# A change to a kernel

A Trainium2 kernel in raw Bass. Each change is traced through the code before it is run; then its result is given, and at the end why.

## The inputs

From the reference program:

~~~python
D_MODEL = 1024
BATCH = 1
SEQ = 256
DEPTH = 1
CHUNK = 64
Q_BLOCK = 128
POOL_WINDOWS = (2, 4, 8, 16)
N_POOL_GROUPS = len(POOL_WINDOWS)
POOL_WIDTH = D_MODEL // 2
POOL_GROUP = POOL_WIDTH // N_POOL_GROUPS
N_HEADS = 4
HEAD_DIM = D_MODEL // 16
V_HEAD_DIM = 2 * HEAD_DIM
QK_WIDTH = N_HEADS * 2 * HEAD_DIM
ATTN_WIDTH = N_HEADS * V_HEAD_DIM
ROT_DIM = HEAD_DIM // 4
ROPE_THETA = 500000.0
N_BRANCHES = 2
IN_WIDTH = POOL_WIDTH + 2 * QK_WIDTH + ATTN_WIDTH + N_BRANCHES * D_MODEL
N_EXPERTS = 32
TOP_K = 4
D_EXPERT = D_MODEL
SWIGLU_LIMIT = 7.0
SWIGLU_ALPHA = 1.702
NORM_EPS = 1e-6
kernel_name = "hybrid_pool_diffattn_moe_block"
_drawn_inputs = setup_inputs
def setup_inputs(seed: int = 0) -> dict:
    key = jax.random.key(seed)
    ks = jax.random.split(key, 26)
    f32 = jnp.float32
    nrm = lambda k, shape, sc: jax.random.normal(k, shape, f32) * sc
    L, D, E, F = DEPTH, D_MODEL, N_EXPERTS, D_EXPERT
    return {
        "x": nrm(ks[0], (BATCH, SEQ, D), 1.0),
        "mix_norm_g": 1.0 + nrm(ks[1], (L, D), 0.05),
        "w_in": nrm(ks[2], (L, D, IN_WIDTH), D ** -0.5),
        "b_branch_gate": nrm(ks[3], (L, N_BRANCHES * D), 0.02),
        "pool_w": nrm(ks[4], (L, N_POOL_GROUPS, POOL_GROUP, POOL_GROUP), POOL_GROUP ** -0.5),
        "pool_scale": 1.0 + nrm(ks[5], (L, POOL_WIDTH), 0.1),
        "pool_up": nrm(ks[6], (L, POOL_WIDTH, D), POOL_WIDTH ** -0.5),
        "q_norm_g": 1.0 + nrm(ks[7], (L, HEAD_DIM), 0.05),
        "k_norm_g": 1.0 + nrm(ks[8], (L, HEAD_DIM), 0.05),
        "lambda_q1": nrm(ks[9], (L, HEAD_DIM), 0.1),
        "lambda_k1": nrm(ks[10], (L, HEAD_DIM), 0.1),
        "lambda_q2": nrm(ks[11], (L, HEAD_DIM), 0.1),
        "lambda_k2": nrm(ks[12], (L, HEAD_DIM), 0.1),
        "subln_g": 1.0 + nrm(ks[13], (L, V_HEAD_DIM), 0.05),
        "attn_up": nrm(ks[14], (L, ATTN_WIDTH, D), ATTN_WIDTH ** -0.5),
        "w_out": nrm(ks[15], (L, D, D), D ** -0.5),
        "ffn_norm_g": 1.0 + nrm(ks[16], (L, D), 0.05),
        "router_w": nrm(ks[17], (L, D, E), D ** -0.5),
        "router_b": nrm(ks[18], (L, E), 0.01),
        "exp_w_gate": nrm(ks[19], (L, E, D, F), D ** -0.5),
        "exp_b_gate": nrm(ks[20], (L, E, F), 0.02),
        "exp_w_up": nrm(ks[21], (L, E, D, F), D ** -0.5),
        "exp_b_up": nrm(ks[22], (L, E, F), 0.02),
        "exp_w_down": nrm(ks[23], (L, E, F, D), F ** -0.5),
        "exp_b_down": nrm(ks[24], (L, E, D), 0.02),
    }
def setup_inputs(seed=0):
    import zlib
    import numpy as np
    out = dict(_drawn_inputs(seed))
    spreads = {}
    factors = {'b_branch_gate': 3.16,
     'lambda_k1': 5.419,
     'exp_b_gate': 7.054,
     'exp_b_up': 8.0,
     'exp_b_down': 6.691}
    for name, (base, spread) in spreads.items():
        noise = np.random.default_rng([zlib.crc32(name.encode()), seed]).standard_normal(out[name].shape)
        drawn = base * np.exp(spread * noise) if base else spread * noise
        out[name] = __import__('jax').numpy.asarray(drawn.astype(out[name].dtype))
    for name, factor in factors.items():
        out[name] = (out[name] * factor).astype(out[name].dtype)
    return out
~~~

## The kernel

This version passes the check below. Parts that the changes do not touch are left out, as marked.

~~~python
from contextlib import ExitStack
import numpy as np
import concourse.bass as bass
from concourse import mybir
ALU = mybir.AluOpType
ACT = mybir.ActivationFunctionType
AX = mybir.AxisListType
F32 = mybir.dt.float32
F32R = mybir.dt.float32r
BF16 = mybir.dt.bfloat16
I32 = mybir.dt.int32
P = 128
D = 1024
S = 256
NT = S // P
NC = D // P
HEADS, HD, VD = 4, 64, 128
QK = HEADS * 2 * HD
POOLW = 512
NG = 4
PAD = 16
CHUNK = 64
ROT = HD // 4
E = 32
TOPK = 4
F = 1024
EPS = 1e-6
LIMIT, ALPHA = 7.0, 1.702
LAM_INIT = 0.8 - 0.6
MASKED = -1e30
NEVER = 3e38
HALF = 512
SLOTS = 8
PIECE = NC * HALF
BLOCK = 64
ROUNDS = S // BLOCK
UNROLL = 5
STEPS = E // UNROLL - 1
PIECES_PER_EXPERT = 6
MATRICES = 3
HOLDS = 5
HOLD = 2 * PIECE
ARENA = HOLD + 10896
C_IDENT, C_TRI, C_ONES, C_IOTA, C_INV, C_COS, C_SIN, C_MINUS, C_WIDTH = 0, 128, 256, 384, 448, 512, 528, 544, 545
R_MIXG, R_BGATE, R_PSCALE, R_SUBLN, R_FFNG, R_ROWS = 0, 32, 48, 52, 53, 61
# ... lines 46 to 60 left out
def build(nc, A, consts, out):
    with ExitStack() as ctx:
        def sb(name, shape, dt=F32):
            return ctx.enter_context(nc.sbuf_tensor(name, shape, dt))
        def sem(name):
            return ctx.enter_context(nc.semaphore(name))
        ps = ctx.enter_context(nc.psum_tensor("ps", [P, 8, HALF], F32))
        with ExitStack() as same_place:
            ring_r = [same_place.enter_context(nc.sbuf_tensor(f"ring_r{k}", [P, PIECE], F32R)) for k in range(SLOTS)]
# ... lines 70 to 72 left out
        gain = sb("gain", [P, 2, 4])
        small = sb("small", [P, 256])
        with nc.sbuf_tensor("arena_r", [P, ARENA], F32R) as arena_r:
            pass
        arena = sb("arena", [P, ARENA])
        ident = con[:, C_IDENT:C_IDENT + P]
# ... lines 79 to 81 left out
        def part(n):
            at = taken[0]
            taken[0] += n
            assert taken[0] <= ARENA, taken[0]
            return arena[:, at:at + n]
        def rounded(at, n):
            return arena_r[:, at:at + n]
# ... lines 89 to 121 left out
        xt = part(NT * D).rearrange("p (t d) -> p t d", t=NT)
# ... lines 123 to 128 left out
        def pair(hi, lo, chunks):
            return tuple(rounded(a, chunks * S).rearrange("p (c s) -> p c s", c=chunks) for a in (hi, lo))
# ... lines 131 to 141 left out
        h_in = h_in_flat.rearrange("p (c h s) -> p c h s", c=4, h=2)
# ... lines 143 to 146 left out
        h_got = part(HALF)
# ... lines 148 to 215 left out
        PARAMS = len(params)
# ... lines 217 to 288 left out
        top_ready = sem("top_ready")
        top_exp = sem("top_exp")
        rw_ready = sem("rw_ready")
        x2T_even = sem("x2T_even")
        x2T_odd = sem("x2T_odd")
        x2T_last = sem("x2T_last")
        part_done = sem("part_done")
        part_moved = sem("part_moved")
        counts_ready = sem("counts_ready")
        four_ready = sem("four_ready")
        mask_ready = sem("mask_ready")
        chosen_ready = sem("chosen_ready")
        rank_done = sem("rank_done")
        lam_exp = sem("lam_exp")
        lam_sum = sem("lam_sum")
        rounds_ready = sem("rounds_ready")
        comb_ready = sem("comb_ready")
        comb_T = sem("comb_T")
        pick_ready = sem("pick_ready")
        first_pick = sem("first_pick")
        gathered = sem("gathered")
        h_in_ready = sem("h_in_ready")
        g_ready = sem("g_ready")
        sig_ready = sem("sig_ready")
        act_ready = sem("act_ready")
        pick_T = sem("pick_T")
        pickT_ready = sem("pickT_ready")
        expert_step = sem("expert_step")
        hg_ready = sem("hg_ready")
        h_turned = sem("h_turned")
        act_T = sem("act_T")
        actT_ready = sem("actT_ready")
        y_ready = sem("y_ready")
        bias_in = sem("bias_in")
        bias_hi = sem("bias_hi")
        bias_ready = sem("bias_ready")
        scattered = sem("scattered")
# ... lines 326 to 330 left out
        def whole(w):
            return w.rearrange("(c p) n -> p c n", p=P)
        def cut(w, half):
            return w[:, :, HALF * half:HALF * (half + 1)]
# ... lines 335 to 339 left out
        Q_P, K_P, V_P, U_P, GA_P, PUP_P, GB_P, AUP_P, WO_P = 0, 1, 2, 3, 4, 6, 7, 9, 10
        FRONT = len(front)
        WO_ORDER = [(0, 0), (1, 0), (0, 1), (1, 1)]
        def wo_count(t, half):
            return WO_ORDER.index((t, half)) + 1
        LAND, HIS, H_SLOT = 4, 3, 7
        SPLIT = [K_P, V_P, U_P, GA_P, GA_P + 1, PUP_P, GB_P, GB_P + 1, AUP_P, WO_P, WO_P + 1]
        def hi_slot(n):
            return LAND + SPLIT.index(n) % HIS
        GB1, WO1 = GB_P + 1, WO_P + 1
        ORDER = [GB1 % LAND, H_SLOT, AUP_P % LAND, hi_slot(AUP_P), WO_P % LAND, hi_slot(WO_P), WO1 % LAND, hi_slot(WO1)]
        LEFT_BY = [None, GB1, AUP_P, WO_P, WO1]
        assert sorted(ORDER) == list(range(SLOTS))
        seat = [ORDER.index(k) for k in range(SLOTS)]
        def as_chunks(ap, wide):
            return ap.rearrange("p (c n) -> p c n", c=4 if wide else NC)
        def front_slot(n, wide=False):
            return as_chunks(ring[:, seat[n % LAND], :], wide)
        def split_piece(n):
            return ring_r[seat[hi_slot(n)]][:], ring_r[seat[n % LAND]][:]
        def split_slot(n, wide=False):
            return tuple(as_chunks(ap, wide) for ap in split_piece(n))
        def hold(k):
            if k == 0:
                return hold_front.rearrange("p (h x) -> p h x", h=2)
            return ring[:, 2 * (k - 1):2 * k, :]
        def hold_chunks(k):
            return hold(k).rearrange("p h (c n) -> p h c n", c=4)
        def landings(k):
            return MATRICES * E // HOLDS + (1 if k < MATRICES * E % HOLDS else 0)
        PASS = MATRICES * UNROLL
        PAIR = MATRICES * (E - 2)
        FINE = E - 5
        GATE30, UP30, GATE31, UP31, DOWN30, DOWN31 = range(PAIR, PAIR + 6)
        TAIL = {DOWN30: ((0, 2), (2, 4)), DOWN31: ((0, 2), (2, 3), (3, 4))}
        def halved(n):
            return matrix(n)[1] == 2 or n % PASS == 6 or n >= MATRICES * FINE
        def lowers(k, end):
            return len([n for n in range(k, end, HOLDS) if halved(n) and n not in TAIL])
        def matrix(n):
            if n < PAIR:
                return divmod(n, MATRICES)
            return ((E - 2, 0), (E - 2, 1), (E - 1, 0), (E - 1, 1), (E - 2, 2), (E - 1, 2))[n - PAIR]
        h_split = tuple(ring_r[seat[H_SLOT]][:, NC * S * i:NC * S * (i + 1)].rearrange("p (c s) -> p c s", c=NC)
                        for i in range(2))
        PARTS = 4
        def lo_count(n, q):
            return PARTS * SPLIT.index(n) + q + 1
        def quarter(ap, q):
            return ap[:, PIECE // PARTS * q:PIECE // PARTS * (q + 1)]
        units = [(t, h) for t in range(NT) for h in range(HEADS)]
        STEPS_ATT = len(units) + 2
# ... lines 392 to 396 left out
        def strip_bank(s):
            return ps[:, strip_no[s] % 2, :]
        def strip_wait(eng, s):
            eng.wait_ge(strip_done, strip_no[s] + 1)
        def strip_release(ins, s):
            ins.then_inc(strip_free[strip_no[s] % 2], 1)
        def strip_read(eng, s):
            eng.wait_ge(strip_free[strip_no[s] % 2], strip_no[s] // 2 + 1)
        def front_piece_free(eng, n):
            last = {Q_P: ("qkv", 1), K_P: ("qkv", 3), V_P: ("qkv", 5), U_P: ("u", 3), GA_P: ("gate", 3),
                    GA_P + 1: ("gate", 7), PUP_P: ("pup", NC - 1), GB_P: ("gate", 11), GB_P + 1: ("gate", 15),
                    AUP_P: ("aup", NC - 1)}
            if n in last:
                strip_wait(eng, last[n])
            else:
                eng.wait_ge(wo_done, wo_count(1, n - WO_P))
        @block.sync
        def _(sp):
            def load_matrix(r, base, n):
# ... lines 416 to 419 left out
                if not at_start:
                    first_half, both_halves = 2 * (n - HOLDS) + 1, 2 * (n - HOLDS) + 2
                    sp.wait_ge(piece_done, of_round + (first_half if halved(n) else both_halves))
                elif not isinstance(r, int):
                    sp.wait_ge(piece_done, r * (E * PIECES_PER_EXPERT))
# ... lines 425 to 443 left out
                for signal, (c0, c1) in zip(tail_before if n == DOWN30 else tail_last, TAIL[n]):
                    sp.dma_start(hold(k)[:, 1, D * c0:D * c1], src[:, 1, D * c0:D * c1]).then_inc(signal, 16)
            def load_round(r):
                for n in range(HOLDS, PASS):
                    load_matrix(r, 0, n)
                with sp.Fori(1, STEPS) as step:
                    for n in range(PASS):
                        load_matrix(r, step * UNROLL, n)
                for n in range(PASS * STEPS, MATRICES * E):
                    load_matrix(r, 0, n)
            sp.dma_start(xt[:, 0, :], A["x"][0, 0:P, :]).then_inc(x_in[0], 16)
            r0, src = rows[0]
            sp.dma_start(prow[r0:r0 + src.shape[0], :], src).then_inc(mix_in, 16)
            sp.dma_start(xt[:, 1, :], A["x"][0, P:S, :]).then_inc(x_in[1], 16)
            for q in range(3):
                sp.dma_start(front_slot(Q_P)[:, 2 * q:2 * q + 2, :], front[Q_P][:, 2 * q:2 * q + 2, :]).then_inc(q_in[q], 16)
            sp.dma_start(front_slot(Q_P)[:, 6:8, :], front[Q_P][:, 6:8, :]).then_inc(slot_in[Q_P % LAND], 16)
            for n, src in enumerate(front):
# ... lines 462 to 466 left out
                if n >= LAND:
                    front_piece_free(sp, n - LAND)
                sp.dma_start(front_slot(n, wide=src.shape[1] == 4), src).then_inc(slot_in[n % LAND], 16)
                if n == PUP_P + LAND:
                    for k, name in enumerate(("exp_b_gate", "exp_b_up", "exp_b_down")):
# ... lines 472 to 498 left out
        def _(pe):
            mm, tr = nc.tensor.matmul, nc.tensor.transpose
            ALL = slice(None)
            def piece_wait(n):
                pe.wait_ge(slot_in[n % LAND], 16 * (n // LAND + 1))
            def split_wait(n, q):
                pe.wait_ge(w_hi, PARTS * SPLIT.index(n) + q + 1)
                pe.wait_ge(w_lo, lo_count(n, q))
            def mm3(dst, a, b, start, stop):
                mm(dst, a[0], b[1], start=start, stop=False)
                mm(dst, a[1], b[0], start=False, stop=False)
                return mm(dst, a[0], b[0], start=False, stop=stop)
            def both(ops, *at):
                return tuple(ap[at] for ap in ops)
            def strip_start(s):
                n = strip_no[s]
                if n >= 2:
                    pe.wait_ge(strip_free[n % 2], n // 2)
# ... lines 517 to 529 left out
            def spread_norm():
                pe.wait_ge(rows_in, 16 * 4)
                tr(ps[:, 1, R_BGATE:R_ROWS], prow[R_BGATE:R_ROWS, :],
                   ident[R_BGATE:R_ROWS, R_BGATE:R_ROWS]).then_inc(cols_T, 1)
                pe.wait_ge(diag_ready, NT)
                for k in range(NT):
                    last = mm(ps[:, 7, P * k:P * (k + 1)], ones_f, diag[:, k, :], start=True, stop=True)
                last.then_inc(spread, 1)
            def q_wait(q):
                if q < 3:
                    pe.wait_ge(q_in[q], 16)
                else:
                    piece_wait(Q_P)
# ... lines 543 to 574 left out
            def by_channel(s, piece, cc):
                strip_start(s)
                columns = slice(P * cc, P * (cc + 1))
                dst = strip_bank(s)[:, 0:S]
                for c in range(NC):
                    if cc == 0 and c % 2 == 0:
                        split_wait(piece, c // 2)
                    last = mm3(dst, both(split_slot(piece), ALL, c, columns), both(h_split, ALL, c),
                               start=(c == 0), stop=(c == NC - 1))
                last.then_inc(strip_done, 1)
            def u_strip(g):
                by_channel(("u", g), U_P, g)
            def gate_strip(c):
                by_channel(("gate", c), (GA_P if c < NC else GB_P) + (c % NC) // 4, c % 4)
            def group_maps():
                pe.wait_ge(par_in, 16 * PARAMS)
                pe.wait_ge(pooled, NG)
                for i in range(2):
                    s = ("group", i)
                    strip_start(s)
                    for g in range(2):
                        last = mm(strip_bank(s)[:, S * g:S * (g + 1)], poolw[:, 2 * i + g, :], pT[:, 2 * i + g, :],
                                  start=True, stop=True)
                    last.then_inc(strip_done, 1)
# ... lines 599 to 644 left out
            def up(kind, piece, src):
                for m in range(NC):
                    strip_start((kind, m))
                    for k in range(4):
                        if m == 0:
                            split_wait(piece, k)
                        last = mm3(strip_bank((kind, m))[:, 0:S],
                                   both(split_slot(piece, wide=True), ALL, k, slice(P * m, P * (m + 1))),
                                   both(src, ALL, k), start=(k == 0), stop=(k == 3))
                    last.then_inc(strip_done, 1)
# ... lines 655 to 670 left out
            def early_logits():
                pe.wait_ge(rw_ready, 1)
                pe.wait_ge(x2T_even, 2)
                for c in range(4):
                    last = mm(ps[E * c:E * (c + 1), 4, 0:S], rw[:, c, :], x2T[:, c, :], start=True, stop=True)
                last.then_inc(part_done, 1)
            def project(t, half):
                for m in range(NC):
                    if t == 0 and half == 0:
                        pe.wait_ge(m_hi, m + 1)
                        pe.wait_ge(m_lo, m + 1)
                    if t == 0 and m % 2 == 0:
                        split_wait(WO_P + half, m // 2)
                    if t == 1 and half == 1 and m == 5:
                        early_logits()
                    last = mm3(ps[:, 4 + 2 * t + half, :], both(m_split, ALL, m, slice(P * t, P * (t + 1))),
                               both(split_slot(WO_P + half), ALL, m), start=(m == 0), stop=(m == NC - 1))
                last.then_inc(wo_done, 1)
            def turn_half(t, q):
                pe.wait_ge(x2_ready, wo_count(t, q))
                for c in range(4):
                    last = tr(ps[:, 2 * t + q, P * c:P * (c + 1)],
                              xt[:, t, P * (4 * q + c):P * (4 * q + c + 1)], ident)
                last.then_inc(x2_T, 1)
            def token_logits(t, q):
                for c in range(4 * q, 4 * q + 4):
                    last = mm(ps[:, 5 + t, 0:E], x2T[:, c, P * t:P * (t + 1)], rw[:, c, :],
                              start=False, stop=(c == NC - 1))
                return last
            def keep_clock(n, bank):
                pe.wait_ge(bias_ready, 1)
                for _ in range(n):
                    mm(ps[:, bank, :], bias_rows[:, 0, 0:P], bias_rows[:, 1, :], start=True, stop=True)
            def start_from_residual(t, half):
                mm(ps[:, 2 * t + half, :], ident, xt[:, t, HALF * half:HALF * (half + 1)], start=True, stop=True)
            project(0, 0)
            project(1, 0)
            turn_half(0, 0)
            project(0, 1)
            turn_half(1, 0)
            project(1, 1)
            turn_half(0, 1)
            pe.wait_ge(part_moved, 1)
            for t in range(NT):
                mm(ps[:, 5 + t, 0:E], part_logit[:, P * t:P * (t + 1)], four_rows, start=True, stop=False)
            turn_half(1, 1)
            pe.wait_ge(x2T_odd, 1)
            token_logits(0, 1).then_inc(logit_first, 1)
            keep_clock(1, 4)
            pe.wait_ge(x2T_last, 1)
            token_logits(1, 1).then_inc(logit_done, 1)
            start_from_residual(0, 0)
            start_from_residual(0, 1)
# ... lines 724 to 727 left out
            mm(ps[:, 5, E:2 * E], ones, chosen[:, 0, :], start=True, stop=False)
            mm(ps[:, 5, E:2 * E], tri, chosen[:, 1, :], start=False, stop=True).then_inc(rank_done, 1)
            for t in range(NT):
                last = mm(ps[0:1, 7, 0:E], ones[:, 0:1], chosen[:, t, :], start=(t == 0), stop=(t == NT - 1))
            last.then_inc(rank_done, 1)
            start_from_residual(1, 0)
            def gather():
                for t in range(NT):
                    for half in range(2):
                        last = mm(ps[BLOCK * half:BLOCK * (half + 1), 6, :], pick[:, t, :],
                                  h2[:, t, HALF * half:HALF * (half + 1)], start=(t == 0), stop=(t == NT - 1))
                last.then_inc(gathered, 1)
            def turn(bank, src):
                for c in range(4):
                    last = tr(ps[:, bank, P * c:P * (c + 1)], src[:, P * c:P * (c + 1)], ident)
                return last
            def scatter(y, weights, signal=None):
                for t in range(NT):
                    for half in range(2):
                        rows = slice(BLOCK * half, BLOCK * (half + 1))
                        last = mm(ps[:, 2 * t + half, :], weights[rows, P * t:P * (t + 1)], y[rows, :],
                                  start=False, stop=True, skip_group_check=True)
                        if signal:
                            last.then_inc(signal, 1)
            def product(r, step, n, bank, src, between=None, fresh=False):
                at = n % HOLDS
                for half in range(2):
                    if half == 1 and between:
                        between()
                    if half == 0:
                        pe.wait_ge(matrix_in[at], r * (16 * landings(at)) + step * (16 * PASS // HOLDS)
                                   + 16 * (n // HOLDS + 1))
                    elif halved(n) and n not in TAIL:
                        pe.wait_ge(lower_in[at], r * (16 * lowers(at, MATRICES * E)) + step * (16 * lowers(at, PASS))
                                   + 16 * lowers(at, n + 1))
                    for c in range(4):
                        if half == 1 and n in TAIL:
                            for landed, (c0, _c1) in zip(tail_before if n == DOWN30 else tail_last, TAIL[n]):
                                if c == c0:
                                    pe.wait_ge(landed, r * 16 + 16)
                        for to in range(2):
                            last = mm(ps[BLOCK * to:BLOCK * (to + 1), bank, :], src[:, c, half, :],
                                      hold_chunks(at)[:, half, c, HALF * to:HALF * (to + 1)],
                                      start=(fresh and half == 0 and c == 0), stop=(half == 1 and c == 3),
                                      skip_group_check=True)
                    last.then_inc(piece_done, 1)
            def biases(k, bank, named):
                mm(ps[:, bank, :], named.rearrange("p h s -> p (h s)"), bias_rows[:, k, :],
                   start=True, stop=False, skip_group_check=True)
            def turn_weights(bank):
                for t in range(NT):
                    last = tr(ps[:, bank, P * t:P * (t + 1)], pickw[:, t].rearrange("p h s -> p (h s)"), ident)
                last.then_inc(pick_T, 1)
            def gate_and_up(r, step, n, i):
                pe.wait_ge(h_in_ready, i + 1)
                biases(0, 4, next_e)
                product(r, step, n, 4, h_in)
                pe.wait_ge(y_ready, i + 1)
                pe.wait_ge(pickT_ready, i + 1)
                scatter(y_e, pickT)
                biases(1, 5, next_e)
                product(r, step, n + 1, 5, h_in)
            def turns(i):
                pe.wait_ge(pick_ready, i + 2)
                gather()
                pe.wait_ge(act_ready, i + 1)
                turn(7, act_out).then_inc(act_T, 1)
                turn_weights(5)
                pe.wait_ge(hg_ready, i + 2)
                turn(6, h_got).then_inc(h_turned, 1)
            def expert(r, step, j):
                i = r * E + step * UNROLL + j
                gate_and_up(r, step, MATRICES * j, i)
                turns(i)
                pe.wait_ge(actT_ready, i + 1)
                product(r, step, MATRICES * j + 2, 7, actT, fresh=True)
            def last_pair(r):
                i = r * E + E - 2
                def turn_last_rows():
                    pe.wait_ge(act_ready, i + 2)
                    turn(6, act_out).then_inc(act_T, 1)
                    turn_weights(5)
                gate_and_up(r, 0, GATE30, i)
                pe.wait_ge(pick_ready, i + 2)
                gather()
                pe.wait_ge(act_ready, i + 1)
                turn(7, act_out).then_inc(act_T, 1)
                pe.wait_ge(hg_ready, i + 2)
                turn(6, h_got).then_inc(h_turned, 1)
                turn_weights(5)
                pe.wait_ge(h_in_ready, i + 2)
                biases(0, 4, next_e)
                product(r, 0, GATE31, 4, h_in)
                pe.wait_ge(pickT_ready, i + 2)
                biases(1, 5, next_e)
                product(r, 0, UP31, 5, h_in)
                pe.wait_ge(actT_ready, i + 1)
                product(r, 0, DOWN30, 7, actT, turn_last_rows, fresh=True)
                pe.wait_ge(y_ready, i + 2)
                scatter(y_e, pickT)
                pe.wait_ge(actT_ready, i + 2)
                product(r, 0, DOWN31, 4, last_actT, fresh=True)
            def experts(r):
                with pe.Fori(0, STEPS) as step:
                    for j in range(UNROLL):
                        expert(r, step, j)
                for j in range(UNROLL * STEPS, E - 2):
                    expert(r, 0, j)
                last_pair(r)
            pe.wait_ge(first_pick, 1)
            pe.wait_ge(h2_ready, 2 * NT)
            gather()
            start_from_residual(1, 1)
            pe.wait_ge(pick_ready, 1)
            pe.wait_ge(hg_ready, 1)
            turn(6, h_got).then_inc(h_turned, 1)
            pe.wait_ge(comb_ready, 1)
            for t in range(NT):
                last = tr(ps[:, 5, P * t:P * (t + 1)], comb_tab[:, t, :], ident)
            last.then_inc(comb_T, 1)
            pe.wait_ge(rounds_ready, 1)
            rounds = pe.value_load(rounds_i[0:1, 0:1], min_val=1, max_val=ROUNDS)
            experts(0)
            with pe.If(rounds > 1):
                with pe.Fori(1, rounds) as r:
                    pe.wait_ge(pickT_ready, r * E + 1)
                    pe.wait_ge(y_ready, r * E + 1)
                    scatter(last_y, last_pickT)
                    pe.wait_ge(pick_ready, r * E + 1)
                    gather()
                    pe.wait_ge(hg_ready, r * E + 1)
                    turn(6, h_got).then_inc(h_turned, 1)
                    experts(r)
            pe.wait_ge(pickT_ready, rounds * E + 1)
            pe.wait_ge(y_ready, rounds * E + 1)
            scatter(last_y, last_pickT, signal=scattered)
        @block.scalar
        def _(act):
            fn = nc.scalar.activation
            act.dma_start(con[:], consts).then_inc(con_in, 16)
            for r0, src in rows[1:]:
                act.dma_start(prow[r0:r0 + src.shape[0], :], src).then_inc(rows_in, 16)
            act.dma_start(gain[:], A["ffn_norm_g"].rearrange("l (p h c) -> p (l h) c", h=2, p=P)).then_inc(gain_in, 16)
            act.wait_ge(zero_col, 1)
            fn(scrap[:, 1:2], scrap[:, 0:1], ACT.Sqrt)
            for t in range(NT):
                act.wait_ge(x_in[t], 16)
                fn(junk[:, t, :], xt[:, t, :], ACT.Square, accum_out=ss[:, t:t + 1]).then_inc(x_sq, 1)
                act.wait_ge(x_var, t + 1)
                fn(rstd[:, t:t + 1], var[:, t:t + 1], ACT.Sqrt).then_inc(x_std, 1)
            def hi_part(n, q):
                k = SPLIT.index(n)
                if q == 0:
                    act.wait_ge(slot_in[n % LAND], 16 * (n // LAND + 1))
                    if k >= HIS:
                        front_piece_free(act, SPLIT[k - HIS])
                hi, _lo = split_piece(n)
                nc.scalar.copy(quarter(hi, q), quarter(ring[:, seat[n % LAND], :], q)).then_inc(w_hi, 1)
            def hi_parts(n):
                for q in range(PARTS):
                    hi_part(n, q)
            for t in range(NT):
                for q in range(2):
                    act.wait_ge(normed_T, 2 * t + q + 1)
                    place = (slice(None), slice(4 * q, 4 * q + 4), slice(P * t, P * (t + 1)))
                    nc.scalar.copy(h_split[0][place], h_normed[place]).then_inc(h_hi, 1)
            hi_parts(K_P)
            for i in range(4):
# ... lines 896 to 921 left out
            def u_copy(g):
                s = ("u", g)
                strip_wait(act, s)
                strip_release(nc.scalar.copy(uT[:, g, PAD:], strip_bank(s)[:, 0:S]), s)
            def gate_tanh(c):
                s = ("gate", c)
                strip_wait(act, s)
                strip_release(fn(gate[:, c, :], strip_bank(s)[:, 0:S], ACT.Tanh, bias=hgate[:, c:c + 1], scale=0.5), s)
            def group_hi():
                for i in range(2):
                    s = ("group", i)
                    strip_wait(act, s)
                    if i == 0:
                        act.wait_ge(pooled, NG)
                    for g in range(2):
                        last = fn(y_split[0][:, 2 * i + g, :], strip_bank(s)[:, S * g:S * (g + 1)], ACT.Copy,
                                  scale=phalf[:, 2 * i + g:2 * i + g + 1])
                    last.then_inc(y_hi, 1)
# ... lines 940 to 944 left out
            def head_squares(t):
                act.wait_ge(o_done, HEADS * (t + 1))
                if t == 0:
                    nc.scalar.copy(otok[:, t, :], ps[:, 3, :])
                fn(junk[:, t, 0:HALF], ps[:, 3, :], ACT.Square).then_inc(o_ready, 1)
            for step in range(STEPS_ATT):
# ... lines 951 to 961 left out
                if 1 <= step <= len(units):
                    t, h = units[step - 1]
                    act.wait_ge(diff_T, step)
                    nc.scalar.copy(diffT[:, (step - 1) % 2, 0:P * (t + 1)], ps[:, 2, 0:P * (t + 1)]).then_inc(diffT_ready, 1)
                if step - 1 == HEADS:
                    head_squares(0)
# ... lines 968 to 985 left out
            for m in range(NC):
                act.wait_ge(merged, m + 1)
                nc.scalar.copy(m_split[0][:, m, :], gate[:, NC + m, :]).then_inc(m_hi, 1)
            act.wait_ge(bias_in, 16 * 12)
            nc.scalar.copy(bias_first, bias_raw).then_inc(bias_hi, 1)
            def squares2(t, half):
                act.wait_ge(x2_ready, wo_count(t, half))
                if wo_count(t, half) > 1:
                    act.wait_ge(x2_sq, wo_count(t, half) - 1)
                fn(junk2, xt[:, t, HALF * half:HALF * (half + 1)], ACT.Square,
                   accum_out=ss2[:, t, half:half + 1]).then_inc(x2_sq, 1)
            def root2(t):
                act.wait_ge(x2_var, t + 1)
                act.wait_ge(x2_sq, wo_count(t, 1))
                fn(rstd[:, t:t + 1], ss2[:, t, 1:2], ACT.Sqrt, scale=1.0 / D, bias=ss[:, t:t + 1]).then_inc(x2_std, 1)
            def normed(t, half):
                act.wait_ge(x2_root, t + 1)
                fn(h2[:, t, HALF * half:HALF * (half + 1)].rearrange("q (c p) -> q p c", c=4),
                   xt[:, t, :].rearrange("q (p h c) -> q p h c", h=2, c=4)[:, :, half, :], ACT.Copy,
                   scale=rstd[:, t:t + 1]).then_inc(h2_ready, 1)
            squares2(0, 0)
            squares2(1, 0)
            squares2(0, 1)
            root2(0)
            act.wait_ge(part_done, 1)
            nc.scalar.copy(part_logit, ps[:, 4, 0:S]).then_inc(part_moved, 1)
            act.wait_ge(x2_T, 3)
            nc.scalar.copy(x2T[:, 4:8, 0:P], ps[:, 1, :].rearrange("p (c s) -> p c s", c=4)).then_inc(x2T_odd, 1)
            squares2(1, 1)
            root2(1)
            act.wait_ge(wo_done, wo_count(1, 1))
            normed(0, 0)
            normed(0, 1)
            normed(1, 0)
            act.wait_ge(top_ready, 1)
            for t in range(NT):
                fn(expo[:, t, :], logit[:, t, :], ACT.Exp, bias=negtop[:, t:t + 1]).then_inc(top_exp, 1)
            act.wait_ge(gathered, 1)
            nc.scalar.copy(h_got, ps[:, 6, :]).then_inc(hg_ready, 1)
            act.wait_ge(comb_T, 1)
            nc.scalar.copy(pickT, ps[:, 5, 0:S]).then_inc(pickT_ready, 1)
            act.wait_ge(rounds_ready, 1)
            rounds = act.value_load(rounds_i[0:1, 0:1], min_val=1, max_val=ROUNDS)
            def expert(r, step, j):
                base = step * UNROLL
                done = r * E + base
                act.wait_ge(g_ready, done + (j + 1))
                fn(sig, g1, ACT.Sigmoid, scale=ALPHA).then_inc(sig_ready, 1)
                act.wait_ge(gathered, done + (j + 2))
                nc.scalar.copy(h_got, ps[:, 6, :]).then_inc(hg_ready, 1)
                act.wait_ge(act_T, done + (j + 1))
                nc.scalar.copy(actT.rearrange("p c h s -> p (c h s)"), ps[:, 7, :]).then_inc(actT_ready, 1)
                act.wait_ge(pick_T, done + (j + 1))
                nc.scalar.copy(pickT, ps[:, 5, 0:S]).then_inc(pickT_ready, 1)
                act.wait_ge(piece_done, done * PIECES_PER_EXPERT + (PIECES_PER_EXPERT * j + 6))
                nc.scalar.copy(y_e, ps[:, 7, :]).then_inc(y_ready, 1)
            def last_pair(r):
                i = r * E + E - 2
                pieces = r * (E * PIECES_PER_EXPERT)
                act.wait_ge(g_ready, i + 1)
                fn(sig, g1, ACT.Sigmoid, scale=ALPHA).then_inc(sig_ready, 1)
                act.wait_ge(gathered, i + 2)
                nc.scalar.copy(h_got, ps[:, 6, :]).then_inc(hg_ready, 1)
                act.wait_ge(act_T, i + 1)
                nc.scalar.copy(actT.rearrange("p c h s -> p (c h s)"), ps[:, 7, :]).then_inc(actT_ready, 1)
                act.wait_ge(pick_T, i + 1)
                nc.scalar.copy(pickT, ps[:, 5, 0:S]).then_inc(pickT_ready, 1)
                act.wait_ge(g_ready, i + 2)
                fn(sig, g1, ACT.Sigmoid, scale=ALPHA).then_inc(sig_ready, 1)
                act.wait_ge(act_T, i + 2)
                nc.scalar.copy(last_actT.rearrange("p c h s -> p (c h s)"), ps[:, 6, :]).then_inc(actT_ready, 1)
                act.wait_ge(pick_T, i + 2)
                nc.scalar.copy(last_pickT, ps[:, 5, 0:S]).then_inc(pickT_ready, 1)
                act.wait_ge(piece_done, pieces + 2 * (DOWN30 + 1))
                nc.scalar.copy(y_e, ps[:, 7, :]).then_inc(y_ready, 1)
                act.wait_ge(piece_done, pieces + 2 * (DOWN31 + 1))
                nc.scalar.copy(last_y, ps[:, 4, :]).then_inc(y_ready, 1)
            def experts(r):
                with act.Fori(0, STEPS) as step:
                    for j in range(UNROLL):
                        expert(r, step, j)
                for j in range(UNROLL * STEPS, E - 2):
                    expert(r, 0, j)
                last_pair(r)
            experts(0)
            with act.If(rounds > 1):
                with act.Fori(1, rounds) as r:
                    act.wait_ge(gathered, r * E + 1)
                    nc.scalar.copy(h_got, ps[:, 6, :]).then_inc(hg_ready, 1)
                    experts(r)
            for t in range(NT):
                act.wait_ge(scattered, 2 * t + 1)
                nc.scalar.copy(y_out[:, t, 0:HALF], ps[:, 2 * t, :]).then_inc(act_out_ready, 1)
            act.wait_ge(act_out_ready, NT)
            act.dma_start(out[0, P:S, 0:HALF], y_out[:, 1, 0:HALF]).then_inc(out_done, 16)
# ... lines 1081 to 1083 left out
            def own(ins):
                steps[0] += 1
                ins.then_inc(pool_step, 1)
                pool.wait_ge(pool_step, steps[0])
# ... lines 1088 to 1119 left out
        def _(dve):
            v = nc.vector
            steps = [0]
            def own(ins):
                steps[0] += 1
                ins.then_inc(dve_step, 1)
                dve.wait_ge(dve_step, steps[0])
            def wide(col, shape, axis):
                return col.unsqueeze(axis).broadcast_to(shape)
            v.memset(scrap[:, 0:1], 1.0).then_inc(zero_col, 1)
# ... lines 1130 to 1144 left out
            for t in range(NT):
                v.tensor_scalar(diag[:, t, :], ident, rstd[:, t:t + 1], None, ALU.mult).then_inc(diag_ready, 1)
            dve.wait_ge(x_var, NT)
            own(v.tensor_scalar(qeps, var, EPS, None, ALU.mult))
# ... lines 1149 to 1161 left out
            def minus(dst, whole_ap, hi):
                return v.tensor_tensor(dst, whole_ap, hi.bitcast(F32), ALU.subtract)
            def lo_part(n, q):
                dve.wait_ge(w_hi, PARTS * SPLIT.index(n) + q + 1)
                hi, lo = split_piece(n)
                minus(quarter(lo, q), quarter(ring[:, seat[n % LAND], :], q), quarter(hi, q)).then_inc(w_lo, 1)
            def lo_parts(n):
                for q in range(PARTS):
                    lo_part(n, q)
# ... lines 1171 to 1213 left out
            def head_sums(t):
                dve.wait_ge(o_ready, t + 1)
                return v.tensor_reduce(oss[:, HEADS * t:HEADS * (t + 1)],
                                       junk[:, t, 0:HALF].rearrange("p (h d) -> p h d", h=HEADS), AX.X, ALU.add)
# ... lines 1218 to 1221 left out
            for step in range(len(units)):
# ... lines 1223 to 1225 left out
                v.tensor_reduce(mx[:, b, :], ps[:, 4 + 2 * b:6 + 2 * b, 0:keys], AX.X, ALU.max,
                                negate=True).then_inc(max_ready, 1)
                dve.wait_ge(exp_ready, 2 * step + 2)
                own(v.reciprocal(rden[:, step:step + 1], den[:, step, 1:2]))
# ... lines 1230 to 1249 left out
            def head_norms():
                dve.wait_ge(o_std, 1)
                own(v.reciprocal(ors, ors))
                for t in range(NT):
                    z = otok[:, t, :].rearrange("p (h d) -> p h d", h=HEADS)
                    full = ps[:, 3, :].rearrange("p (h d) -> p h d", h=HEADS) if t else z
                    v.tensor_tensor(z, full, wide(ors[:, HEADS * t:HEADS * (t + 1)], [P, HEADS, VD], 2),
                                    ALU.mult).then_inc(o_normed, 1)
# ... lines 1258 to 1290 left out
            v.tensor_tensor(of_expert, by_row[:, :, 0, :], by_row[:, :, 1, :], ALU.add)
            v.tensor_tensor(rw, rw, wide(cols[:, R_FFNG:R_FFNG + NC], [P, NC, E], 2), ALU.mult).then_inc(rw_ready, 1)
            dve.wait_ge(x_again, 16 * NT)
            def residual(t, half):
                dve.wait_ge(wo_done, wo_count(t, half))
                z = xt[:, t, HALF * half:HALF * (half + 1)]
                v.tensor_tensor(z, z, ps[:, 4 + 2 * t + half, :], ALU.add).then_inc(x2_ready, 1)
            def first_half(t):
                dve.wait_ge(x2_sq, wo_count(t, 0))
                v.tensor_scalar(ss[:, t:t + 1], ss2[:, t, 0:1], 1.0 / D, EPS, ALU.mult, ALU.add).then_inc(x2_var, 1)
                dve.wait_ge(x2_T, t + 1)
                v.tensor_copy(x2T[:, 0:4, P * t:P * (t + 1)],
                              ps[:, 2 * t, :].rearrange("p (c s) -> p c s", c=4)).then_inc(x2T_even, 1)
            def root_of(t):
                dve.wait_ge(x2_std, t + 1)
                v.reciprocal(rstd[:, t:t + 1], rstd[:, t:t + 1]).then_inc(x2_root, 1)
                dve.wait_ge(x2_root, t + 1)
            def normed(t, half):
                v.tensor_scalar(h2[:, t, HALF * half:HALF * (half + 1)].rearrange("q (c p) -> q p c", c=4),
                                xt[:, t, :].rearrange("q (p h c) -> q p h c", h=2, c=4)[:, :, half, :],
                                rstd[:, t:t + 1], None, ALU.mult).then_inc(h2_ready, 1)
            def logits_of(t):
                own(v.scalar_tensor_tensor(out=logit[:, t, :], in0=ps[:, 5 + t, 0:E], scalar=rstd[:, t:t + 1],
                                           in1=rb, op0=ALU.mult, op1=ALU.add))
                return v.max(top[:, t, :], logit[:, t, :])
# ... lines 1316 to 1335 left out
            v.tensor_tensor(chosen[:], left, logit, ALU.not_equal).then_inc(chosen_ready, 1)
            v.tensor_scalar(negtop, top[:, :, 0], -1.0, None, ALU.mult).then_inc(top_ready, 1)
            dve.wait_ge(rank_done, 1)
            own(v.tensor_tensor(ranks, ps[:, 5, 0:2 * E].rearrange("p (t e) -> p t e", t=NT), chosen[:], ALU.mult))
            def rank_block(r):
                return v.tensor_scalar(rank_tab[:, :, E * r:E * (r + 1)], ranks, -1.0 - BLOCK * r, None, ALU.add)
            own(rank_block(0))
            def select(n):
                for t in range(NT):
                    last = v.tensor_scalar(pick[:, t, :], iota, rank_tab[:, t, bass.ds(n, 1)], None, ALU.is_equal)
                return last
            def weigh(n):
                for t in range(NT):
                    v.tensor_scalar(pickw[:, t], wide(iota, [P, 2, BLOCK], 1), rank_tab[:, t, bass.ds(n, 1)],
                                    comb_tab[:, t, bass.ds(n, 1)], ALU.is_equal, ALU.mult)
            def name_expert(tile, n):
                return v.tensor_copy(tile, of_expert[:, :, bass.ds(n, 1)].broadcast_to([P, 2, BLOCK]))
# ... lines 1353 to 1355 left out
                last = rank_block(r)
            own(last)
            dve.wait_ge(rank_done, 2)
            own(v.tensor_reduce(cnt, ps[0:1, 7, 0:E], AX.X, ALU.max))
            own(v.tensor_scalar(cnt2[:, 0:1], cnt, float(BLOCK), 1.0, ALU.is_gt, ALU.add))
            own(v.scalar_tensor_tensor(out=cnt2[:, 1:2], in0=cnt, scalar=2.0 * BLOCK, in1=cnt2[:, 0:1],
                                       op0=ALU.is_gt, op1=ALU.add))
            v.scalar_tensor_tensor(out=rounds_i[:], in0=cnt, scalar=3.0 * BLOCK, in1=cnt2[:, 1:2],
                                   op0=ALU.is_gt, op1=ALU.add).then_inc(rounds_ready, 1)
            dve.wait_ge(top_exp, NT)
            own(v.tensor_tensor(expo, expo, chosen[:], ALU.mult))
            own(v.tensor_reduce(esum, expo, AX.X, ALU.add))
            own(v.reciprocal(esum, esum))
            own(v.tensor_tensor(combf, expo, wide(esum, [P, NT, E], 2), ALU.mult))
            v.tensor_copy(comb_tab.rearrange("p t (r e) -> p t r e", e=E),
                          combf.unsqueeze(2).broadcast_to([P, NT, ROUNDS, E])).then_inc(comb_ready, 1)
            dve.wait_ge(comb_ready, 1)
            def gathered_in():
                v.tensor_tensor(h_in, ps[:, 6, :].rearrange("p (c h s) -> p c h s", c=4, h=2),
                                wide(gain[:].rearrange("p h c -> p c h"), [P, 4, 2, BLOCK], 3),
                                ALU.mult).then_inc(h_in_ready, 1)
            dve.wait_ge(gain_in, 16)
            dve.wait_ge(h_turned, 1)
            gathered_in()
            dve.wait_ge(rounds_ready, 1)
            rounds = dve.value_load(rounds_i[0:1, 0:1], min_val=1, max_val=ROUNDS)
            def expert(r, step, j):
                base = step * UNROLL
                done = r * E + base
                dve.wait_ge(piece_done, done * PIECES_PER_EXPERT + (PIECES_PER_EXPERT * j + 2))
                v.tensor_scalar(g1, ps[:, 4, :], LIMIT, None, ALU.min).then_inc(g_ready, 1)
                weigh(done + j)
                select(done + (j + 1)).then_inc(pick_ready, 1)
                dve.wait_ge(sig_ready, done + (j + 1))
                v.tensor_tensor(gs, g1, sig, ALU.mult).then_inc(expert_step, 1)
                dve.wait_ge(piece_done, done * PIECES_PER_EXPERT + (PIECES_PER_EXPERT * j + 4))
                swiglu(done * 2 + (2 * j + 2))
                name_expert(next_e, base + (j + 1))
                dve.wait_ge(h_turned, done + (j + 2))
                gathered_in()
            def swiglu(steps_done):
                v.tensor_scalar(u1, ps[:, 5, :], LIMIT, -LIMIT, ALU.min, ALU.max).then_inc(expert_step, 1)
                dve.wait_ge(expert_step, steps_done)
                v.scalar_tensor_tensor(out=act_out.rearrange("q (c p) -> q p c", c=4),
                                       in0=u1.rearrange("q (p c) -> q p c", c=4), scalar=1.0,
                                       in1=gs.rearrange("q (p c) -> q p c", c=4), op0=ALU.add,
                                       op1=ALU.mult).then_inc(act_ready, 1)
            def last_pair(r):
                i = r * E + E - 2
                pieces = r * (E * PIECES_PER_EXPERT)
                dve.wait_ge(piece_done, pieces + 2 * (GATE30 + 1))
                v.tensor_scalar(g1, ps[:, 4, :], LIMIT, None, ALU.min).then_inc(g_ready, 1)
                weigh(i)
                select(i + 1).then_inc(pick_ready, 1)
# ... lines 1410 to 1415 left out
                gathered_in()
                dve.wait_ge(piece_done, pieces + 2 * (GATE31 + 1))
                v.tensor_scalar(g1, ps[:, 4, :], LIMIT, None, ALU.min).then_inc(g_ready, 1)
                weigh(i + 1)
                dve.wait_ge(sig_ready, i + 2)
# ... lines 1421 to 1424 left out
            def experts(r):
                with dve.Fori(0, STEPS) as step:
                    for j in range(UNROLL):
                        expert(r, step, j)
                for j in range(UNROLL * STEPS, E - 2):
                    expert(r, 0, j)
                last_pair(r)
# ... lines 1432 to 1443 left out
_INS = ["x", "mix_norm_g", "w_in", "b_branch_gate", "pool_w", "pool_scale", "pool_up", "q_norm_g", "k_norm_g",
        "lambda_q1", "lambda_k1", "lambda_q2", "lambda_k2", "subln_g", "attn_up", "w_out", "ffn_norm_g",
        "router_w", "router_b", "exp_w_gate", "exp_b_gate", "exp_w_up", "exp_b_up", "exp_w_down", "exp_b_down"]
def kernel(**inputs):
# ... lines 1448 to 1451 left out
    for name in _INS:
        a = np.ascontiguousarray(inputs[name])
        arrays["in_" + name] = a
        aps[name] = nc.dram_tensor("in_" + name, a.shape, mybir.dt.from_np(a.dtype), kind="ExternalInput").ap()
    arrays["shape_constants"] = shape_constants()
    consts = nc.dram_tensor("shape_constants", (P, C_WIDTH), F32, kind="ExternalInput").ap()
    out = nc.dram_tensor("out", (1, S, D), F32, kind="ExternalOutput").ap()
# ... lines 1459 to 1462 left out
~~~

## The check

Each version is built for the chip and then run in the instruction-level simulator with its race detector on. The run must end, and the outputs must be finite and agree with the reference within bounds. A version can fail by a data race, a semaphore race, a deadlock, NaN or inf, wrong values, a read of memory that it has not written, or a refusal by the build. The simulator fills memory that was never written with NaN and refuses most reads of bytes that still belong to an earlier tile. The race detector takes semaphore waits and drains, with what follows from them, as order. Queue order serves between TensorE's matmuls and transposes, except in the row-tile case below; on another engine it does not order a compute instruction's write after an earlier compute instruction's read, whatever the distance. It also counts as data races, when nothing orders them, two engines on one PSUM bank and 32-partition quadrant, reads included; two matmuls from different row tiles of one tiling mode into one bank and quadrant; and two Pool instructions in which different Q7 cores both read or both write the same 16 partitions, the cores being counted from each operand's start partition. A wait on an engine's compute instruction covers its earlier compute instructions. Most reads of SBUF or PSUM bytes last written under another tensor's name are refused, padding included.

## Change 1, to the kernel above

~~~diff
--- before.py
+++ after.py
@@ -304,6 +304,8 @@
         rounds_ready = sem("rounds_ready")
         comb_ready = sem("comb_ready")
         comb_T = sem("comb_T")
+        hg_right = sem("hg_right")
+        h_in_low = sem("h_in_low")
         pick_ready = sem("pick_ready")
         first_pick = sem("first_pick")
         gathered = sem("gathered")
@@ -701,8 +703,10 @@
                 pe.wait_ge(bias_ready, 1)
                 for _ in range(n):
                     mm(ps[:, bank, :], bias_rows[:, 0, 0:P], bias_rows[:, 1, :], start=True, stop=True)
-            def start_from_residual(t, half):
-                mm(ps[:, 2 * t + half, :], ident, xt[:, t, HALF * half:HALF * (half + 1)], start=True, stop=True)
+            def start_from_residual(t, half, part=None):
+                at, wide = (0, HALF) if part is None else (HALF // 2 * part, HALF // 2)
+                mm(ps[:, 2 * t + half, at:at + wide], ident, xt[:, t, HALF * half + at:HALF * half + at + wide],
+                   start=True, stop=True)
             project(0, 0)
             project(1, 0)
             turn_half(0, 0)
@@ -781,7 +785,7 @@
             def gate_and_up(r, step, n, i):
                 pe.wait_ge(h_in_ready, i + 1)
                 biases(0, 4, next_e)
-                product(r, step, n, 4, h_in)
+                product(r, step, n, 4, h_in, lambda: pe.wait_ge(h_in_low, i + 1))
                 pe.wait_ge(y_ready, i + 1)
                 pe.wait_ge(pickT_ready, i + 1)
                 scatter(y_e, pickT)
@@ -817,7 +821,7 @@
                 turn_weights(5)
                 pe.wait_ge(h_in_ready, i + 2)
                 biases(0, 4, next_e)
-                product(r, 0, GATE31, 4, h_in)
+                product(r, 0, GATE31, 4, h_in, lambda: pe.wait_ge(h_in_low, i + 2))
                 pe.wait_ge(pickT_ready, i + 2)
                 biases(1, 5, next_e)
                 product(r, 0, UP31, 5, h_in)
@@ -837,10 +841,12 @@
             pe.wait_ge(first_pick, 1)
             pe.wait_ge(h2_ready, 2 * NT)
             gather()
-            start_from_residual(1, 1)
+            start_from_residual(1, 1, 0)
             pe.wait_ge(pick_ready, 1)
             pe.wait_ge(hg_ready, 1)
+            pe.wait_ge(hg_right, 1)
             turn(6, h_got).then_inc(h_turned, 1)
+            start_from_residual(1, 1, 1)
             pe.wait_ge(comb_ready, 1)
             for t in range(NT):
                 last = tr(ps[:, 5, P * t:P * (t + 1)], comb_tab[:, t, :], ident)
@@ -1021,7 +1027,7 @@
             for t in range(NT):
                 fn(expo[:, t, :], logit[:, t, :], ACT.Exp, bias=negtop[:, t:t + 1]).then_inc(top_exp, 1)
             act.wait_ge(gathered, 1)
-            nc.scalar.copy(h_got, ps[:, 6, :]).then_inc(hg_ready, 1)
+            nc.scalar.copy(h_got[:, 0:2 * P], ps[:, 6, 0:2 * P]).then_inc(hg_ready, 1)
             act.wait_ge(comb_T, 1)
             nc.scalar.copy(pickT, ps[:, 5, 0:S]).then_inc(pickT_ready, 1)
             act.wait_ge(rounds_ready, 1)
@@ -1371,9 +1377,11 @@
                           combf.unsqueeze(2).broadcast_to([P, NT, ROUNDS, E])).then_inc(comb_ready, 1)
             dve.wait_ge(comb_ready, 1)
             def gathered_in():
-                v.tensor_tensor(h_in, ps[:, 6, :].rearrange("p (c h s) -> p c h s", c=4, h=2),
-                                wide(gain[:].rearrange("p h c -> p c h"), [P, 4, 2, BLOCK], 3),
-                                ALU.mult).then_inc(h_in_ready, 1)
+                for half, signal in enumerate((h_in_ready, h_in_low)):
+                    v.tensor_tensor(h_in[:, :, half, :], ps[:, 6, :].rearrange("p (c h s) -> p c h s", c=4, h=2)[:, :, half, :],
+                                    wide(gain[:, half, :], [P, 4, BLOCK], 2), ALU.mult).then_inc(signal, 1)
+            dve.wait_ge(gathered, 1)
+            v.tensor_copy(h_got[:, 2 * P:], ps[:, 6, 2 * P:]).then_inc(hg_right, 1)
             dve.wait_ge(gain_in, 16)
             dve.wait_ge(h_turned, 1)
             gathered_in()
~~~

### Trace

1. The hunks in the diff's order.
   - Two semaphores, `hg_right` and `h_in_low`, are added.
   - `start_from_residual` gains `part`. With a part it writes 256 columns of bank `2 * t + half` and reads the matching columns of `xt`.
   - `gate_and_up` passes a `between` that waits `h_in_low` at `i + 1`; `last_pair` does the same for GATE31 at `i + 2`.
   - TensorE's opening: bank 3 is seeded in two parts, part 0 before and part 1 after the first `turn(6, h_got)`, and a wait on `hg_right` is added.
   - ScalarE's first copy of bank 6 shrinks to columns 0:256 of `h_got`.
   - VectorE's `gathered_in` becomes two instructions, one per half. Before its first call VectorE waits `gathered` at 1 and copies columns 256:512 of bank 6 to `h_got`, incrementing `hg_right`.

2. Semaphores and the hang question. `hg_right` goes 0 to 1 once and is waited at 1 once. `gathered_in` increments `h_in_ready` and `h_in_low` once per call, so both counts agree: 1 after the opening call, and `done + (j + 2)` after the call in expert j. For i = 0 the gate waits 1; for i = 12 it waits 13; GATE31 with i = 30 waits 32. Could VectorE's new wait on `gathered` close a cycle? The first `gather()` needs `first_pick` and `h2_ready` at 4. `normed` of ScalarE precedes its `top_ready` wait, and the printed selection work of VectorE precedes the new wait. The line that increments `first_pick` is in a left-out part, but the old `dve.wait_ge(h_turned, 1)` stood a few lines later and depended on the same `gathered`. TensorE then waits `hg_ready` and `hg_right`, neither of which needs a later TensorE instruction. No cycle appears.

3. Split of `h_in`. Does any product read half 1 before it is written? In `product`, `if half == 1 and between: between()` runs before the first half-1 matmul of the gate, and the up product follows on the same queue. Half 0 is covered by `h_in_ready`. For overwriting, `gathered_in` waits `h_turned` at `done + (j + 2)`, an increment on a TensorE turn issued after the up product; TensorE matmuls complete in program order, so the old reads are over. Closed.

4. Bank 6 after the split. Could the next `gather()` overwrite bank 6 while VectorE is still reading half 1? TensorE has passed `h_in_low` at `i + 1` in the gate before `turns(i)` gathers again. The second instruction is covered directly.

5. Operands. `h_in[:, :, half, :]` is [128, 4, 64], the view of bank 6 is [128, 4, 64], and `wide(gain[:, half, :], [P, 4, BLOCK], 2)` stretches [128, 4] to the same shape. There is one PSUM input and one SBUF input. `h_got[:, 2 * P:]` is fp32 in SBUF, and both engines may read PSUM. `turn(6, h_got)` waits both writers, so all 512 columns exist before it. ScalarE's later whole-tile write to `h_got` follows `gathered` at 2, which follows that turn. Nothing is illegal here.

6. The two opening copies of bank 6. ScalarE: `act.wait_ge(gathered, 1)` then `nc.scalar.copy(h_got[:, 0:2 * P], ps[:, 6, 0:2 * P])`. VectorE: `dve.wait_ge(gathered, 1)` then `v.tensor_copy(h_got[:, 2 * P:], ps[:, 6, 2 * P:])`. Both cover 128 partitions, hence all four quadrants of bank 6; the columns are disjoint. Does that save them? The Trainium skill's PSUM page states that ScalarE and VectorE on one bank and quadrant collide even at disjoint columns and even when both only read.

7. Is there an order between those copies by another path? Toward VectorE: ScalarE's copy increments only `hg_ready`. TensorE waits it and then increments `h_turned`, but VectorE waits `h_turned` after its copy. Its last printed earlier wait on ScalarE, `dve.wait_ge(top_exp, NT)`, is met by Exp activations that precede ScalarE's copy, so it does not cover it. `comb_ready` is VectorE's own. Toward ScalarE: before its copy it waits `top_ready` and `gathered`; VectorE's copy increments `hg_right`, waited only by TensorE after the gather. ScalarE's next wait, `comb_T`, comes after its copy. VectorE's chain of reductions and reciprocals probably makes its copy later in time, but elapsed time is no order for the detector. In the old code VectorE reached bank 6 only behind `h_turned`, hence behind `hg_ready`. The two reads are unordered: a PSUM bank conflict.

8. The split seed of bank 3. `start_from_residual(1, 1, 0)` writes columns 0:256 with `start=True`. `start_from_residual(1, 1, 1)` writes columns 256:512, again with `start=True`. Does the second harm the first? The Trainium skill's PSUM page says a first matmul clears the written bits over the whole 2 KiB bank on the quadrants it writes, leaving the data. After part 1 the bits of columns 0:256 are clear, while the residual is still stored there.

9. Following that on: the first `scatter(y_e, pickT)` issues `mm(ps[:, 2 * t + half, :], ..., start=False, stop=True, skip_group_check=True)`. For t = 1, half = 1 this hits bank 3, overwrites columns 0:256 where bits are clear, and adds in 256:512. The residual of tokens 128 to 255, channels 512 to 767, is lost. Later scatters accumulate on the wrong base. Residual entries are of order one, so the output would be finite and wrong. Banks 0 to 2 keep one whole start each and are sound.

10. Remaining places. The later `xt` read by part 1 finds no printed writer of `xt` after the residual additions. Bank 3 has no other printed access between part 0 and part 1. Two more semaphores are a small growth; the total is not printed.

11. Weighing. Two faults stand, both independent of schedule. The unordered ScalarE and VectorE reads of bank 6 are met at the opening of the expert phase, while the run is still going; the lost residual in bank 3 shows only when outputs are compared. The forecast is a data race on PSUM bank 6, with wrong values behind it.

Verdict before the run: it fails with a data race (chance of passing: 3 in 100).

### Result

The version failed with a data race.

~~~text
PsumBankConflict: PSUM bank conflict (core 0): DVE READ(ps) and the earlier Activation READ(ps) both use PSUM bank 6, partitions 0-31, and nothing orders them: the earlier instruction is Activation instruction #153 and engine DVE is only synchronized with Activation instructions through #152.
Prior Instruction I-4478 : ACT TensorCopy wait:S[gathered]>=1 out=[dt.float32@arena_set+10240:[[19088, 128], [1, 256]]] in=[dt.float32@ps_set+3072:[[4096, 128], [1, 256]]]  update:S[hg_ready]++1
Current Instruction I-5383 : DVE TensorCopy wait:S[gathered]>=1 out=[dt.float32@arena_set+10496:[[19088, 128], [1, 256]]] in=[dt.float32@ps_set+3328:[[4096, 128], [1, 256]]]  update:S[hg_right]++1
~~~

## Trying a fix

Steps 6 and 7 found it: Activation #153, I-4478, and the DVE copy I-5383 read bank 6 behind `gathered` alone, DVE being synchronized through #152. DVE must wait `hg_ready`. Steps 8 and 9 hold too: the second seed of bank 3 must not start anew.

~~~diff
--- before.py
+++ after.py
@@ -707,5 +707,5 @@
                 at, wide = (0, HALF) if part is None else (HALF // 2 * part, HALF // 2)
                 mm(ps[:, 2 * t + half, at:at + wide], ident, xt[:, t, HALF * half + at:HALF * half + at + wide],
-                   start=True, stop=True)
+                   start=not part, stop=True, skip_group_check=True)
             project(0, 0)
             project(1, 0)
@@ -1381,5 +1381,5 @@
                     v.tensor_tensor(h_in[:, :, half, :], ps[:, 6, :].rearrange("p (c h s) -> p c h s", c=4, h=2)[:, :, half, :],
                                     wide(gain[:, half, :], [P, 4, BLOCK], 2), ALU.mult).then_inc(signal, 1)
-            dve.wait_ge(gathered, 1)
+            dve.wait_ge(hg_ready, 1)
             v.tensor_copy(h_got[:, 2 * P:], ps[:, 6, 2 * P:]).then_inc(hg_right, 1)
             dve.wait_ge(gain_in, 16)
~~~

Count 1 of `hg_ready` comes from the ScalarE copy, so the two reads are ordered; its second increment follows a gather behind VectorE's `pick_ready`. Part 0 clears bank 3's bits and part 1 overwrites columns 256:512 where they are clear. Risks left: part 1 reads `xt` after `h_turned`, and half 0 of `h_in` is read while interleaved half 1 is written. Both are probably disjoint, so a pass is likely. Chance of passing: 84 in 100.

The patched version passed the check.

The run confirms that waiting `hg_ready` orders the two reads of bank 6; the patched version was not run on a chip. The patch cures the fault and adds no more order than that pair needs. It gives up the overlap of the two opening copies, while the split of `h_in` and of the seed stays. The hunk with `start=not part` was not run alone, so its need rests on steps 8 and 9.

## Why change 1 failed

The deciding rule, stated by the check and the Trainium skill's PSUM page, is that two engines may not touch one bank and 32-partition quadrant unordered. Before the change one ScalarE copy moved the whole bank, and VectorE's next read stood behind `h_turned`.

A chip is exposed too: that page records error 1004 and wrong data for overlapping ScalarE and VectorE reads of one bank and quadrant. Whether these two copies would overlap in time on a chip is not known, since neither version was run on one.

The trace in hindsight. The forecast was right, by the right cause; steps 6 and 7 decided it. One sentence of step 7 is too wide: that the old VectorE reached bank 6 only behind `h_turned` holds only after the opening gather, since the printed `residual` and `logits_of` read `ps[:, 4 + 2 * t + half, :]` and `ps[:, 5 + t, 0:E]`, which is bank 6 for t = 1 (half = 0 in `residual`). The conclusion does not rest on those earlier reads. The result bears out step 7's remark that elapsed time gives no order. Steps 8 and 9 named a second fault in bank 3; its wrong values are not run here. The patched version lacks it, since `start=not part` makes part 1 start with False. Step 2 left `first_pick`'s increment unseen, and step 10 left the semaphore total unformed.

To carry over. When one engine's PSUM evacuation is split between ScalarE and VectorE, check that the two pieces are ordered, by a semaphore wait or by what follows from one, or that they lie in different banks or quadrants; disjoint columns and a shared producer wait are not enough. When a PSUM seed that later matmuls add to is split by columns, check that no later piece in the same bank and quadrant has `start=True`.
